# RMSNorm sum of squares: tile additions moved from TensorE to VectorE, with a new semaphore and a third staging buffer

A Trainium2 kernel in raw Bass, reviewed for correctness before it was run.

## The reference

~~~python
import math
import jax, jax.numpy as jnp
from jax import lax
import numpy as np
D_MODEL = 1024
BATCH = 1
SEQ = 512
DEPTH = 2
DEC_BATCH = 8
DEC_SEQ = 4
PAST_LEN = 1024
PAGE_SIZE = 128
N_BRANCH = 4
D_BR = D_MODEL // N_BRANCH
HEAD_DIM = 64
N_HEADS = D_BR // HEAD_DIM
CONV_W = 3
POOL_WINDOWS = (2, 4, 8, 16)
POOL_GROUP = D_BR // len(POOL_WINDOWS)
POOL_CTX = max(POOL_WINDOWS) - 1
RANK_W = D_MODEL // 16
RANK_A = D_MODEL // 16
RANK_G = D_MODEL // 8
D_CONV_IN = 3 * D_BR
D_RWKV_IN = 3 * D_BR + RANK_W + RANK_A + RANK_G
D_POOL_IN = D_BR
D_SB_IN = 3 * D_BR
D_IN = D_CONV_IN + D_RWKV_IN + D_POOL_IN + D_SB_IN
IN_SPLITS = (D_CONV_IN, D_CONV_IN + D_RWKV_IN, D_CONV_IN + D_RWKV_IN + D_POOL_IN)
RWKV_SPLITS = (D_BR, 2 * D_BR, 3 * D_BR, 3 * D_BR + RANK_W, 3 * D_BR + RANK_W + RANK_A)
D_FF = ((8 * D_MODEL // 3 + 127) // 128) * 128
N_MOD = 9
SB_BLOCK = 128
SB_BIAS_INIT = -8.0
EPS = 1e-6
LNX_EPS = 64e-5
kernel_name = 'hybrid_conv_rwkv7_pool_stickbreak_step'
def rmsnorm(x, g):
    xf = x.astype(jnp.float32)
    y = xf * lax.rsqrt(jnp.mean(xf * xf, axis=-1, keepdims=True) + EPS)
    return (y * g.astype(jnp.float32)).astype(x.dtype)
def heads(t):
    return t.reshape(t.shape[:-1] + (N_HEADS, HEAD_DIM)).astype(jnp.float32)
def swiglu(u, w_up, w_down):
    h = u @ w_up
    a, b = jnp.split(h, 2, axis=-1)
    return (jax.nn.silu(a) * b) @ w_down
def short_conv_mixer(p, conv_prev, conv_w):
    b_gate, c_gate, xv = jnp.split(p, 3, axis=-1)
    z = c_gate * xv
    z_ext = jnp.concatenate([conv_prev.astype(z.dtype), z], axis=1)
    T = z.shape[1]
    y = conv_w[0] * z_ext[:, 0:T]
    for i in range(1, CONV_W):
        y = y + conv_w[i] * z_ext[:, i:i + T]
    return b_gate * y, z_ext[:, -(CONV_W - 1):]
def rwkv7_mixer(p, shift_prev, wkv_prev, mu, w0, w_w2, a0, w_a2, w_g2, k_k, k_a, r_k, lnx_g, lnx_b):
    B, T, _ = p.shape
    p_prev = jnp.concatenate([shift_prev[:, None, :].astype(p.dtype), p[:, :-1]], axis=1)
    xs = p + (p_prev - p) * mu
    r, k, v, wd, ad, gd = jnp.split(xs, RWKV_SPLITS, axis=-1)
    w_log = -jax.nn.softplus(-(w0 + jnp.tanh(wd) @ w_w2)) - 0.5
    decay = jnp.exp(-jnp.exp(w_log.astype(jnp.float32)))
    a = jax.nn.sigmoid(a0 + ad @ w_a2)
    g = jax.nn.sigmoid(gd) @ w_g2
    kk = heads(k * k_k)
    kk = kk / jnp.maximum(jnp.sqrt(jnp.sum(kk * kk, axis=-1, keepdims=True)), 1e-12)
    k = k * (1.0 + (a - 1.0) * k_a)
    r_h, w_h, k_h, v_h, a_h = heads(r), heads(decay), heads(k), heads(v), heads(a)
    def step(S, inp):
        r_t, w_t, k_t, v_t, kk_t, a_t = inp
        sa = jnp.einsum('bhij,bhj->bhi', S, -kk_t)
        S = (S * w_t[:, :, None, :] + sa[..., None] * (kk_t * a_t)[:, :, None, :]
             + v_t[..., None] * k_t[:, :, None, :])
        return S, jnp.einsum('bhij,bhj->bhi', S, r_t)
    seq = tuple(jnp.moveaxis(t, 1, 0) for t in (r_h, w_h, k_h, v_h, kk, a_h))
    S_last, y = lax.scan(step, wkv_prev.astype(jnp.float32), seq)
    y = jnp.moveaxis(y, 0, 1)
    mean = jnp.mean(y, axis=-1, keepdims=True)
    var = jnp.mean(jnp.square(y - mean), axis=-1, keepdims=True)
    y = (y - mean) * lax.rsqrt(var + LNX_EPS) * heads(lnx_g) + heads(lnx_b)
    bonus = jnp.sum(r_h * k_h * heads(r_k), axis=-1, keepdims=True) * v_h
    out = (y + bonus).reshape(B, T, D_BR).astype(p.dtype) * g
    return out, p[:, -1], S_last
def pool_mixer(p, pool_prev, pos0, w_pool, pool_scale):
    B, T, _ = p.shape
    z_ext = jnp.concatenate([pool_prev.astype(p.dtype), p], axis=1).astype(jnp.float32)
    cs = jnp.concatenate([jnp.zeros((B, 1, D_BR), jnp.float32), jnp.cumsum(z_ext, axis=1)], axis=1)
    pos = pos0 + jnp.arange(T)
    outs = []
    for gi, w in enumerate(POOL_WINDOWS):
        sl = slice(gi * POOL_GROUP, (gi + 1) * POOL_GROUP)
        s = cs[:, POOL_CTX + 1:POOL_CTX + 1 + T, sl] - cs[:, POOL_CTX + 1 - w:POOL_CTX + 1 - w + T, sl]
        cnt = jnp.minimum(w, pos + 1).astype(jnp.float32)[None, :, None]
        outs.append(s / cnt - z_ext[:, POOL_CTX:, sl])
    d = jnp.stack(outs, axis=2).astype(p.dtype)
    y = jnp.einsum('btgc,gcd->btgd', d, w_pool).reshape(B, T, D_BR) * pool_scale
    return y, z_ext[:, -POOL_CTX:].astype(p.dtype)
def stick_breaking(q, k, v, qpos, kpos, sb_bias):
    z = jnp.einsum('bqhd,bkhd->bhqk', q.astype(jnp.float32), k.astype(jnp.float32)) * (HEAD_DIM ** -0.5)
    z = z + sb_bias.astype(jnp.float32)[None, :, None, None]
    causal = kpos[None, :] < qpos[:, None]
    log_keep = jnp.where(causal, jax.nn.log_sigmoid(-z), 0.0)
    after = lax.cumsum(log_keep, axis=3, reverse=True) - log_keep
    A = jnp.where(causal, jnp.exp(jax.nn.log_sigmoid(z) + after), 0.0)
    return jnp.einsum('bhqk,bkhd->bqhd', A, v.astype(jnp.float32)).astype(v.dtype)
def sb_attention(q, k_all, v_all, pos0, sb_bias):
    B, T, H, d = q.shape
    kpos = jnp.arange(k_all.shape[1])
    qpos = pos0 + jnp.arange(T)
    blk = SB_BLOCK if T % SB_BLOCK == 0 else T
    nb = T // blk
    qb = jnp.moveaxis(q.reshape(B, nb, blk, H, d), 1, 0)
    pb = qpos.reshape(nb, blk)
    o = lax.map(lambda args: stick_breaking(args[0], k_all, v_all, args[1], kpos, sb_bias), (qb, pb))
    return jnp.moveaxis(o, 0, 1).reshape(B, T, H * d)
def trunk_layer(l, x, c, pos0, k_past, v_past, conv_prev, shift_prev, wkv_prev, pool_prev, P):
    B, T, D = x.shape
    mod = (jax.nn.silu(c) @ P['ada_w'][l] + P['ada_b'][l]).reshape(B, N_MOD, D)
    sh1, sc1, g1, sh2, sc2, g2, sh3, sc3, g3 = [mod[:, i][:, None, :] for i in range(N_MOD)]
    ng = P['norm_g'][l]
    u = rmsnorm(x, ng[0]) * (1.0 + sc1) + sh1
    x = x + 0.5 * g1 * swiglu(u, P['w_ffn_up'][l, 0], P['w_ffn_down'][l, 0])
    u = rmsnorm(x, ng[1]) * (1.0 + sc2) + sh2
    proj = u @ P['w_in'][l]
    p_conv, p_rwkv, p_pool, p_sb = jnp.split(proj, IN_SPLITS, axis=-1)
    y_a, conv_new = short_conv_mixer(p_conv, conv_prev, P['conv_w'][l])
    y_b, shift_new, wkv_new = rwkv7_mixer(
        p_rwkv, shift_prev, wkv_prev, P['rwkv_mu'][l], P['rwkv_w0'][l], P['rwkv_w2'][l],
        P['rwkv_a0'][l], P['rwkv_a2'][l], P['rwkv_g2'][l], P['rwkv_k_k'][l], P['rwkv_k_a'][l],
        P['rwkv_r_k'][l], P['rwkv_lnx_g'][l], P['rwkv_lnx_b'][l])
    y_c, pool_new = pool_mixer(p_pool, pool_prev, pos0, P['pool_w'][l], P['pool_scale'][l])
    q, k, v = jnp.split(p_sb, 3, axis=-1)
    q = rmsnorm(q.reshape(B, T, N_HEADS, HEAD_DIM), P['q_norm_g'][l])
    k = rmsnorm(k.reshape(B, T, N_HEADS, HEAD_DIM), P['k_norm_g'][l])
    v = v.reshape(B, T, N_HEADS, HEAD_DIM)
    k_all = jnp.concatenate([k_past.astype(k.dtype), k], axis=1)
    v_all = jnp.concatenate([v_past.astype(v.dtype), v], axis=1)
    y_d = sb_attention(q, k_all, v_all, pos0, P['sb_bias'][l])
    merged = jnp.zeros_like(x)
    for i, y_i in enumerate((y_a, y_b, y_c, y_d)):
        merged = merged + jax.nn.sigmoid(u @ P['w_gate'][l, i]) * (y_i @ P['w_branch'][l, i])
    x = x + g2 * (merged @ P['w_out'][l])
    u = rmsnorm(x, ng[2]) * (1.0 + sc3) + sh3
    x = x + 0.5 * g3 * swiglu(u, P['w_ffn_up'][l, 1], P['w_ffn_down'][l, 1])
    return x, (k, v, conv_new, shift_new, wkv_new, pool_new)
def setup_inputs(seed: int = 0) -> dict:
    key = jax.random.key(seed)
    keys = list(jax.random.split(key, 48))
    f32 = jnp.float32
    L = DEPTH
    def nrm(shape, scale):
        return jax.random.normal(keys.pop(), shape, f32) * scale
    def near(shape, base):
        return base + nrm(shape, 0.02)
    n_pages = PAST_LEN // PAGE_SIZE
    n_used = DEC_BATCH * n_pages
    n_phys = (n_used * 5 + 3) // 4
    page_table = jax.random.permutation(keys.pop(), n_phys)[:n_used].reshape(DEC_BATCH, n_pages).astype(jnp.int32)
    return {
        'x_prompt': nrm((BATCH, SEQ, D_MODEL), 1.0),
        'x_sample': nrm((DEC_BATCH, DEC_SEQ, D_MODEL), 1.0),
        'c_prompt': nrm((BATCH, D_MODEL), 1.0),
        'c_sample': nrm((DEC_BATCH, D_MODEL), 1.0),
        'cache_k': nrm((L, n_phys, PAGE_SIZE, N_HEADS, HEAD_DIM), 1.0),
        'cache_v': nrm((L, n_phys, PAGE_SIZE, N_HEADS, HEAD_DIM), 1.0),
        'page_table': page_table,
        'state_conv': nrm((L, DEC_BATCH, CONV_W - 1, D_BR), 0.5),
        'state_shift': nrm((L, DEC_BATCH, D_RWKV_IN), 0.5),
        'state_wkv': nrm((L, DEC_BATCH, N_HEADS, HEAD_DIM, HEAD_DIM), 0.5),
        'state_pool': nrm((L, DEC_BATCH, POOL_CTX, D_BR), 0.5),
        'ada_w': nrm((L, D_MODEL, N_MOD * D_MODEL), 0.5 * D_MODEL ** -0.5),
        'ada_b': nrm((L, N_MOD * D_MODEL), 0.02),
        'norm_g': near((L, 3, D_MODEL), 1.0),
        'w_ffn_up': nrm((L, 2, D_MODEL, 2 * D_FF), D_MODEL ** -0.5),
        'w_ffn_down': nrm((L, 2, D_FF, D_MODEL), D_FF ** -0.5),
        'w_in': nrm((L, D_MODEL, D_IN), D_MODEL ** -0.5),
        'conv_w': nrm((L, CONV_W, D_BR), CONV_W ** -0.5),
        'rwkv_mu': jax.random.uniform(keys.pop(), (L, D_RWKV_IN), f32),
        'rwkv_w0': nrm((L, D_BR), 1.0),
        'rwkv_w2': nrm((L, RANK_W, D_BR), 0.1 * RANK_W ** -0.5),
        'rwkv_a0': nrm((L, D_BR), 0.1),
        'rwkv_a2': nrm((L, RANK_A, D_BR), RANK_A ** -0.5),
        'rwkv_g2': nrm((L, RANK_G, D_BR), RANK_G ** -0.5),
        'rwkv_k_k': near((L, D_BR), 0.85),
        'rwkv_k_a': near((L, D_BR), 1.0),
        'rwkv_r_k': nrm((L, D_BR), 0.1),
        'rwkv_lnx_g': near((L, D_BR), 1.0),
        'rwkv_lnx_b': nrm((L, D_BR), 0.02),
        'pool_w': nrm((L, len(POOL_WINDOWS), POOL_GROUP, POOL_GROUP), POOL_GROUP ** -0.5),
        'pool_scale': near((L, D_BR), 1.0),
        'q_norm_g': near((L, HEAD_DIM), 1.0),
        'k_norm_g': near((L, HEAD_DIM), 1.0),
        'sb_bias': SB_BIAS_INIT + nrm((L, N_HEADS), 0.5),
        'w_gate': nrm((L, N_BRANCH, D_MODEL, D_MODEL), D_MODEL ** -0.5),
        'w_branch': nrm((L, N_BRANCH, D_BR, D_MODEL), D_BR ** -0.5),
        'w_out': nrm((L, D_MODEL, D_MODEL), D_MODEL ** -0.5),
    }
def reference(x_prompt, x_sample, c_prompt, c_sample, cache_k, cache_v, page_table,
              state_conv, state_shift, state_wkv, state_pool,
              ada_w, ada_b, norm_g, w_ffn_up, w_ffn_down, w_in, conv_w,
              rwkv_mu, rwkv_w0, rwkv_w2, rwkv_a0, rwkv_a2, rwkv_g2, rwkv_k_k, rwkv_k_a, rwkv_r_k,
              rwkv_lnx_g, rwkv_lnx_b, pool_w, pool_scale, q_norm_g, k_norm_g, sb_bias,
              w_gate, w_branch, w_out):
    P = {'ada_w': ada_w, 'ada_b': ada_b, 'norm_g': norm_g, 'w_ffn_up': w_ffn_up,
         'w_ffn_down': w_ffn_down, 'w_in': w_in, 'conv_w': conv_w, 'rwkv_mu': rwkv_mu,
         'rwkv_w0': rwkv_w0, 'rwkv_w2': rwkv_w2, 'rwkv_a0': rwkv_a0, 'rwkv_a2': rwkv_a2,
         'rwkv_g2': rwkv_g2, 'rwkv_k_k': rwkv_k_k, 'rwkv_k_a': rwkv_k_a, 'rwkv_r_k': rwkv_r_k,
         'rwkv_lnx_g': rwkv_lnx_g, 'rwkv_lnx_b': rwkv_lnx_b, 'pool_w': pool_w,
         'pool_scale': pool_scale, 'q_norm_g': q_norm_g, 'k_norm_g': k_norm_g, 'sb_bias': sb_bias,
         'w_gate': w_gate, 'w_branch': w_branch, 'w_out': w_out}
    bp = x_prompt.shape[0]
    bs = x_sample.shape[0]
    n_pages = page_table.shape[1]
    past_len = n_pages * PAGE_SIZE
    dt = x_prompt.dtype
    hp, hs = x_prompt, x_sample
    new_p = [[] for _ in range(6)]
    new_s = [[] for _ in range(6)]
    for l in range(DEPTH):
        hp, st_p = trunk_layer(
            l, hp, c_prompt, 0,
            jnp.zeros((bp, 0, N_HEADS, HEAD_DIM), dt), jnp.zeros((bp, 0, N_HEADS, HEAD_DIM), dt),
            jnp.zeros((bp, CONV_W - 1, D_BR), dt), jnp.zeros((bp, D_RWKV_IN), dt),
            jnp.zeros((bp, N_HEADS, HEAD_DIM, HEAD_DIM), jnp.float32),
            jnp.zeros((bp, POOL_CTX, D_BR), dt), P)
        k_past = cache_k[l][page_table].reshape(bs, past_len, N_HEADS, HEAD_DIM)
        v_past = cache_v[l][page_table].reshape(bs, past_len, N_HEADS, HEAD_DIM)
        hs, st_s = trunk_layer(l, hs, c_sample, past_len, k_past, v_past, state_conv[l],
                               state_shift[l], state_wkv[l], state_pool[l], P)
        for lst, a in zip(new_p, st_p):
            lst.append(a)
        for lst, a in zip(new_s, st_s):
            lst.append(a)
    k_prompt, v_prompt, conv_prompt, shift_prompt, wkv_prompt, pool_prompt = [jnp.stack(a, axis=0) for a in new_p]
    k_sample, v_sample, conv_sample, shift_sample, wkv_sample, pool_sample = [jnp.stack(a, axis=0) for a in new_s]
    return (hp, hs, k_prompt, v_prompt, conv_prompt, shift_prompt, wkv_prompt, pool_prompt,
            k_sample, v_sample, conv_sample, shift_sample, wkv_sample, pool_sample)
_drawn_inputs = setup_inputs
def setup_inputs(seed=0):
    import zlib
    import numpy as np
    out = dict(_drawn_inputs(seed))
    spreads = {}
    factors = {'cache_k': 8.0,
     'cache_v': 8.0,
     'rwkv_w2': 4.05,
     'rwkv_k_k': 8.0,
     'rwkv_lnx_g': 8.0,
     'rwkv_lnx_b': 8.0,
     'pool_scale': 8.0,
     'q_norm_g': 8.0,
     'k_norm_g': 2.812,
     'sb_bias': 6.499}
    for name, (base, spread) in spreads.items():
        noise = np.random.default_rng([zlib.crc32(name.encode()), seed]).standard_normal(out[name].shape)
        drawn = base * np.exp(spread * noise) if base else spread * noise
        out[name] = __import__('jax').numpy.asarray(drawn.astype(out[name].dtype))
    for name, factor in factors.items():
        out[name] = (out[name] * factor).astype(out[name].dtype)
    return out
~~~

## The kernel before

This version passed the check below.

Parts that the change does not touch are left out, as marked.

~~~python
from contextlib import ExitStack
import numpy as np
import concourse.bass as bass
from concourse import mybir
F32 = mybir.dt.float32
I32 = mybir.dt.int32
ALU = mybir.AluOpType
ACT = mybir.ActivationFunctionType
P = 128
D_MODEL, DEPTH = 1024, 2
KT = D_MODEL // P
TP, NSEQ, TD = 512, 8, 4
TS = NSEQ * TD
T = TP + TS
HALF = T // 2
NTT = TP // P
D_BR, HD, NH = 256, 64, 4
FF = 2816
FT = FF // P
DOWN_K = FT // 2
D_IN = 2816
NIN = D_IN // P
PAGE, NPAGE, NPHYS = 128, 8, 80
CH = 64
EPS, LNX_EPS = 1e-6, 64e-5
WINDOWS = (2, 4, 8, 16)
CTX = 15
R = 4
PANEL = 2048
NEG = -1e30
P_CONV, P_POOL, P_RWKV, P_Q, P_K, P_V = 0, 6, 8, 16, 18, 20
IN_FROM = (8, 9, 10, 7, 0, 1, 2, 3, 4, 5, 6)
IN_ORDER = (8, 9, 10, 3, 0, 1, 2, 4, 5, 6, 7)
NBOTH = 7
# ... lines 35 to 37 left out
SCANM = S4U + 4 * TS
INVC = SCANM + T
SEQM = INVC + 32
BIAS = SEQM + NSEQ
NCST = BIAS + 3
def constants():
    c = np.zeros((P, NCST), np.float32)
    i, j = np.meshgrid(np.arange(P), np.arange(P), indexing="ij")
    def same(n):
        return i // n == j // n
    for at, m in ((IDENT, i == j), (ONES, i >= 0), (BLK, same(HD)), (TRI, i >= j), (CAUS, i < j),
                  (M16U, same(16) & (i < j)), (M16L, same(16) & (i > j)),
                  (E32L, same(32) & ~same(16) & (i > j)), (E64L, same(64) & ~same(32) & (i > j)),
# ... lines 51 to 69 left out
SCONV = PBD + 256
SSHIFT = SCONV + 2 * NSEQ * 2
SPOOL = SSHIFT + 8 * NSEQ
SWKV = SPOOL + 2 * NSEQ * CTX
NLP = SWKV + 2 * NSEQ * HD
SEG = {0: (0, 0, 512), 1: (1, 0, 384), 2: (2, 0, 256), 3: (1, 384, 128)}
OFF = {kt: 512 * b + c for kt, (b, c, _) in SEG.items()}
BRANCH_ORDER = (0, 2, 3, 1)
ADA_FIRST, ADA_IN = 8, 6
STAGES = [("ada", ADA_FIRST, ADA_FIRST), ("up0", 2 * FT, 2 * FT), ("down0", 16, 16),
# ... lines 80 to 87 left out
PARTS = _at
# ... lines 89 to 96 left out
LOADS = _cnt
# ... lines 98 to 115 left out
VEC_LINKS, ACT_LINKS, RW_LINKS = 117, 17, 5
# ... lines 117 to 121 left out
def build(nc, xT, cT, cst_d, lp_d, pages_d, w_ada, w_up, w_down, w_in, w_gate, w_branch, w_out,
          cache_d, o_y, o_k, o_v, o_conv, o_shift, o_wkv, o_pool):
    ctx = ExitStack()
    with ctx:
        def sb(name, shape, dt=F32):
            return ctx.enter_context(nc.sbuf_tensor(name, shape, dt))
        def signal(name, per_layer, credit=0, unit=1):
            return Signal(ctx.enter_context(nc.semaphore(name)), per_layer, credit, unit)
# ... lines 130 to 159 left out
        CR = 4 * 1024
        cache, at = carve(0, 4, 4, 256)
        sq, at1 = carve(at, 2, T)
        rs, at1 = carve(at1, T)
        gt, at1 = carve(at1, 2, T)
        ptmp, at1 = carve(at1, T)
        wsum1, at1 = carve(at1, 4, 4, P)
# ... lines 167 to 179 left out
        NZ = 1280
# ... lines 181 to 228 left out
        MrbT = wb[:, 1024:1536].rearrange("p (h n) -> p h n", h=4)
        MrkT = wb[:, 1536:2048].rearrange("p (h n) -> p h n", h=4)
        xtf = xt2.rearrange("p f n -> p (f n)")
        turned, vt, r0 = xtf[:, 0:512], xtf[:, 512:768], xtf[:, 768:1024]
        bptok, kptok = xtf[:, 0:256], xtf[:, 256:512]
        rtail = sb("rtail", [P, 3 * 256 + 4 + 16])
        sat = rtail[:, 0:256]
        sbd = rtail[:, 256:512].rearrange("p (f n) -> p f n", f=2)
        stmp = rtail[:, 512:768].rearrange("p (f n) -> p f n", f=2)
        pend = rtail[:, 768:772].rearrange("p (f n) -> p f n", f=2)
        pends = rtail[:, 772:788].rearrange("p (f n) -> p f n", f=2)
        wsum = (masked_room[:, :].rearrange("p (s k n) -> p s k n", s=4, k=4), wsum1)
        tsum = y[:, :, :].rearrange("p a (b n) -> p (a b) n", n=HALF).rearrange("p (s k) n -> p s k n", s=4)
        first_out, second_out, third_out = early[:, 0, :], early[:, 1, :], early[:, 2, :]
        gate1, gate2 = gt[:, 0, 0:HALF], gt[:, 0, HALF:T]
        c12, c21 = gt[:, 1, 0:HALF], gt[:, 1, HALF:T]
        ps = ctx.enter_context(nc.psum_tensor("ps", [P, 8, 512], F32))
        MODC = 480
        def pair(b):
            return ps[:, 2 * b:2 * b + 2, 0:HALF]
        def halves(v):
            return v.rearrange("p (a n) -> p a n", a=2)
        pause = sb("pause", [P, 64])
        paused = [0]
        def pause_col():
            paused[0] += 1
            return pause[:, paused[0] - 1:paused[0]]
        def settled(bank=None):
            if bank is None:
                nc.vector.memset(pause_col(), 0.0)
            else:
                nc.tensor.matmul(ps[:, bank, 0:1], cst[:, ONES:ONES + P], cst[:, 0:1], start=True, stop=True)
        def next_bank(q):
            return 4 * ((q + 1) % 2) + 3
        def kept(j, c):
            if j < NBOTH:
                return (in_dve if c else in_act), j + 1
# ... lines 266 to 269 left out
            return v.rearrange("p (s t) -> p s t", s=NSEQ)
        def over(v, n):
            return v.unsqueeze(2).to_broadcast([v.shape[0], v.shape[1], n])
        def across(v, n):
            return v.unsqueeze(1).to_broadcast([v.shape[0], n, v.shape[1]])
        loaded = [signal(f"panel_loaded{s}", LOADS[s], unit=16) for s in range(R)]
        lp_loaded = signal("params_loaded", 1, unit=16)
        start_loaded = signal("start_loaded", 0, unit=16)
        pages_loaded = signal("pages_loaded", 0, unit=16)
        cache_loaded = [signal(f"cache_loaded{s}", 8 * 4, unit=16) for s in range(4)]
        stored = signal("states_stored", 3, credit=16, unit=16)
        kv_stored = signal("kv_stored", 2, unit=16)
        wkv_stored = signal("wkv_stored", 3, credit=16, unit=16)
        y_stored = signal("y_stored", 0, unit=16)
        part = signal("part_done", PARTS, credit=1)
        mod_done = signal("mod_tiles", 36, credit=4)
        csil_done = signal("csil_done", 0)
        sq_done = signal("squares", 24)
        sum_done = signal("square_sums", 24)
        rt_done = signal("roots", 3)
        un_done = signal("normed", 24)
        up_done = signal("u_prompt", 24)
        us_done = signal("u_sample", 3)
        t_sums = signal("token_sums", 2 * 4)
        w_sums = signal("weight_sums", 2 * FT * 4)
        wi_pe = signal("up_products", 2 * FT * 7)
        wi_act = signal("up_scalar", 2 * FT * 3)
        wi_dve = signal("up_vector", 2 * FT * 6)
        h_done = signal("hidden", 2 * FT, credit=2)
        x_done = signal("x_tiles", 24, credit=2)
        in_act = signal("proj_act", 22 - NBOTH, credit=2)
        in_dve = signal("proj_dve", NBOTH, credit=2)
        gate_done = signal("gate_sigmoid", 8)
        merge_done = signal("merged", 8, credit=2)
        fill_gate = signal("half_gates", 48, credit=1)
        fill_sum = signal("half_merged", 48, credit=1)
        so_ready = signal("states_staged", 3)
# ... lines 307 to 326 left out
        RW_PE, RW_DVE, RW_ACT = 10 + 2 * 3 + 1, 8 + 2 * 2 + 1, 6 + 2
# ... lines 328 to 343 left out
        def _(sp_):
# ... lines 345 to 348 left out
            def source(stage, l, i, s):
# ... lines 350 to 356 left out
                if stage == "in":
                    if i < 2 * ADA_IN and i % 2:
                        return w_ada[l * 36 + (ADA_FIRST + FT + i // 2)]
                    return w_in[l * 11 + (i // 2 if i < 2 * ADA_IN else i - ADA_IN)]
# ... lines 361 to 366 left out
                return srcs[stage][l * per + (i + f * n)]
            for l in range(DEPTH):
                sp_.wait_ge(mix_done.sem, mix_done.upto(l, 0))
                sp_.wait_ge(wkv_stored.sem, wkv_stored.upto(l, 0))
                sp_.dma_start(lp[:, :], lp_d[l]).then_inc(lp_loaded.sem, 16)
                prev = [None] * R
                for stage, n, _ in STAGES:
                    def load(i, s, wait):
                        width = (DOWN_K * P if stage.startswith("down") else
                                 512 if stage.startswith("gate") and s % 2 else PANEL)
                        sp_.wait_ge(part.sem, wait)
                        sp_.dma_start(ring[:, s, 0:width], source(stage, l, i, s))\
                            .then_inc(loaded[s].sem, 16)
                    slots = 2 if stage == "gate_d" else R
                    by_turn = stage == "up0" or stage.startswith("gate")
                    for i in range(n):
                        slot = i % slots
                        before = prev[slot] if i < slots else last_part(stage, i - slots)
                        load(i // slots if by_turn else i, slot, part.upto(l, before or 0))
                    for slot in range(slots):
                        prev[slot] = last_part(stage, (n - 1 - slot) // slots * slots + slot)
            sp_.wait_ge(x_done.sem, x_done.upto(DEPTH, 0))
            sp_.dma_start(o_y, x[:, :, :]).then_inc(y_stored.sem, 16)
            sp_.wait_ge(y_stored.sem, 16)
            sp_.wait_ge(stored.sem, stored.upto(DEPTH, 0))
            sp_.wait_ge(kv_stored.sem, kv_stored.upto(DEPTH, 0))
            sp_.wait_ge(wkv_stored.sem, wkv_stored.upto(DEPTH, 0))
        @block.gpsimd
        def _(pool):
            pool.dma_start(pages[:, :], pages_d).then_inc(pages_loaded.sem, 16)
            pool.wait_ge(pages_loaded.sem, 16)
            for l in range(DEPTH):
                def cache_loads(first, last):
                    for n in range(first, last):
                        kv, turn, s = n // 16, n // 4 % 4, n % 4
                        pool.wait_ge(cache_used.sem, cache_used.upto(l, n - 3))
                        for pg in range(4):
# ... lines 404 to 406 left out
                            dst = cache[:, s, pg, :]
                            pool.dma_start(dst, cache_d[kv * (DEPTH * NPHYS) + l * NPHYS + page])\
                                .then_inc(cache_loaded[s].sem, 16)
                def weight_sums(f):
                    for q in range(FT):
# ... lines 412 to 415 left out
                        pool.wait_ge(loaded[slot].sem, loaded[slot].upto(l, LOAD0[f"up{f}"][slot] + place // R + 1))
                        if l or unit >= 2:
                            pool.wait_ge(wi_pe.sem, wi_pe.upto(l, 7 * (unit - 2) + 7))
                        nc.gpsimd.tensor_tensor(sums[:, 0], a21, a22, ALU.add).then_inc(w_sums.sem, 1)
# ... lines 420 to 426 left out
                cache_loads(4, 32)
                weight_sums(1)
        @block.tensor
        def _(pe_):
            def mm(out, lhsT, rhs, start=True, stop=True, skip=False):
                return nc.tensor.matmul(out, lhsT, rhs, start=start, stop=stop, skip_group_check=skip)
            def cmat(at, n=P, rows=P):
                return cst[0:rows, at:at + n]
            def tile(b, w, c0, rhs, k0=0, nk=KT, ks=256, first=True, last=True):
                for k in range(nk):
                    for hf in range(2):
                        m = mm(ps[:, 2 * b + hf, 0:HALF], w[:, k * ks + c0:k * ks + c0 + P],
                               rhs[:, k0 + k, hf * HALF:hf * HALF + HALF],
                               start=first and k == 0, stop=last and k == nk - 1)
                return m
            def panel(l, stage, it, s, turn=0):
                pe_.wait_ge(loaded[s].sem, loaded[s].upto(l, LOAD0[stage][s] + turn + 1 + it))
            def sum_squares(l, n):
                for k in range(KT):
                    pe_.wait_ge(sq_done.sem, sq_done.upto(l, 8 * n + k + 1))
                    for hf in range(2):
                        m = mm(ps[:, 6 + hf, 0:HALF], cmat(ONES), sq[:, k % 2, hf * HALF:hf * HALF + HALF],
                               start=k == 0, stop=k == KT - 1)
                    m.then_inc(sum_done.sem, 1)
            def wait_u(l, n):
                pe_.wait_ge(up_done.sem, up_done.upto(l, 8 * n + 8))
                pe_.wait_ge(us_done.sem, us_done.upto(l, n + 1))
            def modulation(s, bank):
                for c in range(2):
                    for k in range(KT):
                        m = mm(ps[:, bank, MODC + c * 9:MODC + c * 9 + 9],
                               ring[:, s, k * 256 + c * P:k * 256 + c * P + P], csil[:, k, :],
                               start=k == 0, stop=k == KT - 1)
                m.then_inc(part.sem, 1)
            def ffn(l, f):
                sum_squares(l, 2 * f)
                wait_u(l, 2 * f)
                def product(bank, w, v, first, frees=False):
                    for k in range(4):
                        m = mm(ps[:, bank, 0:HALF], w(k), v(k), start=first and k == 0, stop=k == 3, skip=True)
                        if frees and k == 0:
                            m.then_inc(part.sem, 1)
                    m.then_inc(wi_pe.sem, 1)
# ... lines 470 to 512 left out
                with pe_.Fori(0, KT // 2) as it:
                    for b in range(2):
                        pe_.wait_ge(x_done.sem, x_done.upto(l, 16 * f + b - 1 + it * 2))
                        for hf in range(2):
                            panel(l, f"down{f}", it, 2 * b + hf)
                            tile(b, ring[:, 2 * b + hf, :], 0, hid, DOWN_K * hf, DOWN_K, P,
                                 first=hf == 0, last=hf == 1).then_inc(part.sem, 1)
            pe_.wait_ge(start_loaded.sem, 48)
            pe_.wait_ge(csil_done.sem, 1)
            for l in range(DEPTH):
                pe_.wait_ge(x_done.sem, x_done.upto(l, 0))
                settled(7)
# ... lines 525 to 532 left out
                for j in range(11):
                    place = in_place(j)[0]
                    panel(l, "in", 0, place % R, place // R)
                    for c in range(2):
                        g, n = kept(j - 2, c) if j >= 2 else (in_dve if c else in_act, j - 1)
                        pe_.wait_ge(g.sem, g.upto(l, n))
                        if c and 0 < j <= ADA_IN:
                            pe_.wait_ge(mod_done.sem, mod_done.upto(l, ADA_FIRST + FT + j))
                        tile((2 * j + c) % 4, ring[:, place % R, :], c * P, u).then_inc(part.sem, 1)
# ... lines 542 to 547 left out
                for i in range(4):
                    m = tile(i, cmat(BLK), 0, sqk, i, 1)
                m.then_inc(qk_sum.sem, 1)
                pe_.wait_ge(pool_in.sem, pool_in.upto(l, 1))
# ... lines 552 to 555 left out
                for tt in range(4):
                    for ft in range(2):
                        nc.tensor.transpose(ps[:, tt // 2, (tt % 2) * 256 + ft * P:(tt % 2) * 256 + ft * P + P],
                                            proj[:, P_V + ft, tt * P:tt * P + P], cmat(IDENT))
                for ft in range(2):
                    m = nc.tensor.transpose(ps[0:TS, 2, ft * P:ft * P + P], proj[:, P_V + ft, TP:T],
                                            cmat(IDENT))
                m.then_inc(vt_pe.sem, 1)
                pe_.wait_ge(vt_act.sem, vt_act.upto(l, 1))
# ... lines 565 to 567 left out
                def fill(stage, f, a, b, it=0):
                    first, y0, step = (0, 4 * (f // 16), 0) if stage == "gate_ac" else (32, 6, 4)
                    pair_, c, hf = f // 4, f // 2 % 2, f % 2
                    sg = 2 * pair_ % R
                    cols = slice(hf * HALF, hf * HALF + HALF)
                    for j in range(a, b):
                        gate = j < KT
                        if j in (0, KT) and f % 4 == 0:
                            panel(l, stage, it, sg + j // KT, 2 * pair_ // R)
                        if j == 0:
# ... lines 578 to 587 left out
                def scores(h):
# ... lines 589 to 594 left out
                    for n in range(4 * h, 4 * h + 4):
                        s, hf = n // 2, n % 2
                        pe_.wait_ge(cache_loaded[n % 4].sem, cache_loaded[n % 4].upto(l, 4 * (n // 4 + 1)))
                        for pg in range(4):
                            for f2 in range(2):
                                o = ps[:, 6 + hf, pg * P + f2 * 64:pg * P + f2 * 64 + 64]\
                                    .rearrange("p (h q) -> p h q", h=2)[:, :, s * TD:s * TD + TD]
                                m = mm(o, cache[:, n % 4, pg, f2 * P:f2 * P + P],
# ... lines 603 to 605 left out
                for h in range(NH):
                    po = HD * (h % 2)
                    pe_.wait_ge(at_dve.sem, at_dve.upto(l, 3 * h + 2))
                    for kt in (3, 2, 1, 0):
                        b, c0, w = SEG[kt]
                        o0 = OFF[kt]
                        for k2 in range(NTT - 1, kt, -1):
                            w2 = SEG[k2][2]
                            mm(ps[:, b, c0 + w - w2:c0 + w], cmat(ONES), sp[:, OFF[k2]:OFF[k2] + w2],
                               start=k2 == NTT - 1, stop=False, skip=True)
                        m = mm(ps[:, b, c0:c0 + w], cmat(TRI), sp[:, o0:o0 + w], start=kt == NTT - 1,
                               skip=True)
                    m.then_inc(at_pe.sem, 1)
# ... lines 619 to 639 left out
                for b in range(2):
                    n = 4 if b == 0 else 3
                    mm(ps[:, 2 + b, :], cmat(TRI), sp[:, b * 512:b * 512 + 512], stop=False, skip=True)
                    mm(ps[:, 2 + b, 0:n * P], cmat(ONES), rd[:, 4 * b:4 * b + n, :], start=False, stop=False,
                       skip=True)
                    mm(ps[:, 2 + b, :], cmat(ONES), across(spn[:, :], 4), start=False, skip=True)
                m = mm(ps[0:TS, 0, 0:P], cst[:, TRI:TRI + TS], spn[:, :])
                m.then_inc(de_pe.sem, 1)
# ... lines 648 to 653 left out
                for n in range(16):
                    s, hf = n // 2, n % 2
                    pe_.wait_ge(cache_loaded[n % 4].sem, cache_loaded[n % 4].upto(l, 16 + 4 * (n // 4 + 1)))
                    for pg in range(4):
# ... lines 658 to 679 left out
                for ft in range(2):
                    m = tile(2 + ft, cmat(BLK), 0, bon, ft, 1)
                m.then_inc(rp_pe.sem, 1)
                pe_.wait_ge(rp_dve.sem, rp_dve.upto(l, 4))
                for ft in range(2):
                    m = tile(2 + ft, cmat(BLK), 0, bon, ft, 1)
                m.then_inc(rp_pe.sem, 1)
                def heads(b, lhsT, rhs, n=P, rows=P):
# ... lines 688 to 695 left out
                with pe_.Fori(0, NTT) as tt:
# ... lines 697 to 705 left out
                    for ft in range(2):
                        nc.tensor.transpose(ps[:, 7, ft * P:ft * P + P], Bp[:, ft, :], cmat(IDENT))
                        nc.tensor.transpose(ps[:, 7, 256 + ft * P:256 + ft * P + P], Kp[:, ft, :], cmat(IDENT))
                    for ft in range(2):
                        m = nc.tensor.transpose(ps[:, 6, ft * P:ft * P + P], stmp[:, ft, :], cmat(IDENT))
                    m.then_inc(rw_pe.sem, 1)
                    fill("gate_d", 0, 0, 3, tt)
# ... lines 713 to 733 left out
                    for q, (ET, xa) in enumerate(((ET32, MF), (E64, ME))):
# ... lines 735 to 737 left out
                        for h in range(NH):
                            m = nc.tensor.transpose(ps[:, 1, h * P:h * P + P], xa[:, h, :], cmat(IDENT))
                        m.then_inc(rw_pe.sem, 1)
                        fill("gate_d", 1, 8 if q else 3, 10 if q else 5, tt)
# ... lines 742 to 744 left out
                    for c in range(2):
# ... lines 746 to 754 left out
                        for ft in range(2):
                            mm(ps[:, 6, 256 + ft * P + q0:256 + ft * P + q0 + CH], sbd[:, ft, :], Rt[:, ft, rows],
                               start=c == 0 and ft == 0, stop=False, skip=True)
                        fill("gate_d", 3 if c else 2, 4, 7, tt)
                        pe_.wait_ge(rw_act.sem, tile_act(7 + c))
# ... lines 760 to 787 left out
                for ft in range(2):
                    nc.tensor.transpose(ps[0:TS, 5, ft * P:ft * P + P], Bp[:, ft, 0:TS], cmat(IDENT))
                    nc.tensor.transpose(ps[0:TS, 5, 256 + ft * P:256 + ft * P + P], Kp[:, ft, 0:TS],
                                        cmat(IDENT))
                for ft in range(2):
                    m = nc.tensor.transpose(ps[0:TS, 6, ft * P:ft * P + P], v_[:, ft, TP:T], cmat(IDENT))
                m.then_inc(rs_pe.sem, 1)
                pe_.wait_ge(rs_dve.sem, rs_dve.upto(l, 2))
# ... lines 796 to 798 left out
                def by_seq(b, rhs, first):
                    for h in range(NH):
                        ft, po = h // 2, HD * (h % 2)
                        for s in range(NSEQ):
                            m = mm(ps[po:po + HD, b, ft * TS + s * TD:ft * TS + s * TD + TD],
                                   lp[:, SWKV + (ft * NSEQ + s) * HD:SWKV + (ft * NSEQ + s) * HD + HD],
                                   rhs[:, h, s * TD:s * TD + TD], start=first and h < 2 and s == 0,
                                   stop=False, skip=True)
                    return m
# ... lines 808 to 816 left out
                for ft in range(2):
                    m = nc.tensor.transpose(ps[0:TS, 2, ft * P:ft * P + P], stmp[:, ft, 0:TS], cmat(IDENT))
                m.then_inc(rs_pe.sem, 1)
                pe_.wait_ge(rs_dve.sem, rs_dve.upto(l, 4))
# ... lines 821 to 841 left out
                for n in range(2):
                    pe_.wait_ge(gn_dve.sem, gn_dve.upto(l, n + 1))
                    for ft in range(2):
                        m = tile(ft, cmat(BLK), 0, yb if n == 0 else e2, ft, 1)
                    m.then_inc(gn_pe.sem, 1)
                pe_.wait_ge(mix_done.sem, mix_done.upto(l, 1))
# ... lines 848 to 859 left out
                for s in range(4):
                    panel(l, "out", 0, s)
                    for c in range(2):
                        pe_.wait_ge(x_done.sem, x_done.upto(l, 8 + 2 * s + c - 1))
                        tile(c, ring[:, s, :], c * P, merged).then_inc(part.sem, 1)
                ffn(l, 1)
        @block.scalar
        def _(act):
            own = [0]
            def link(layer, ins):
                own[0] += 1
                ins.then_inc(act_own.sem, 1)
                act.wait_ge(act_own.sem, act_own.upto(layer, own[0]))
            def f(out, in_, func, **kw):
                return nc.scalar.activation(out, in_, func, **kw)
            def norm(l, n):
                for k in range(KT):
                    act.wait_ge(x_done.sem, x_done.upto(l, 8 * n - 7 + k if n else 0))
                    if k >= 2:
                        act.wait_ge(sum_done.sem, sum_done.upto(l, 8 * n + k - 1))
                    f(sq[:, k % 2, :], x[:, k, :], ACT.Square).then_inc(sq_done.sem, 1)
                act.wait_ge(sum_done.sem, sum_done.upto(l, 8 * n + 8))
                link(l, f(halves(rs[:, :]), pair(3), ACT.Ln, scale=1.0 / D_MODEL, bias=cst[:, BIAS:BIAS + 1]))
                f(rs[:, :], rs[:, :], ACT.Exp, scale=-0.5).then_inc(rt_done.sem, 1)
                for k in range(KT):
                    act.wait_ge(un_done.sem, un_done.upto(l, 8 * n + k + 1))
                    f(u[:, k, 0:TP], u[:, k, 0:TP], ACT.Identity, scale=mod_a[:, 8 * n + k, 0:1],
                      bias=mod[:, 24 * n + k, 0:1]).then_inc(up_done.sem, 1)
            def ffn(l, n):
                norm(l, 2 * n)
                for q in range(FT):
                    unit, bx = n * FT + q, 3 * (q % 2)
                    act.wait_ge(wi_pe.sem, wi_pe.upto(l, 7 * unit + 1))
                    if q:
                        act.wait_ge(wi_dve.sem, wi_dve.upto(l, 6 * (unit - 1) + 4))
                    f(first_out, ps[:, bx, 0:HALF], ACT.Copy).then_inc(wi_act.sem, 1)
                    act.wait_ge(wi_pe.sem, wi_pe.upto(l, 7 * unit + 3))
                    act.wait_ge(h_done.sem, h_done.upto(l, unit))
                    f(gate1, ps[:, bx, 0:HALF], ACT.Silu).then_inc(wi_act.sem, 1)
                    act.wait_ge(wi_dve.sem, wi_dve.upto(l, 6 * unit + 5))
                    f(gate2, c12, ACT.Silu).then_inc(wi_act.sem, 1)
            act.wait_ge(start_loaded.sem, 48)
            f(csil[:, :, :], csil[:, :, :], ACT.Silu).then_inc(csil_done.sem, 1)
            for l in range(DEPTH):
                own[0] = 0
                ffn(l, 0)
                norm(l, 1)
                for j in range(11):
# ... lines 908 to 911 left out
                    if j == 3:
                        act.wait_ge(in_act.sem, in_act.upto(l, 2))
                        act.wait_ge(in_dve.sem, in_dve.upto(l, 2))
                        f(sqk[:, :, :], proj[:, P_Q:P_Q + 4, :], ACT.Square).then_inc(qk_sq.sem, 1)
                act.wait_ge(qk_sum.sem, qk_sum.upto(l, 1))
                for i in range(4):
# ... lines 918 to 1033 left out
                with act.Fori(0, 2) as g:
                    for q in range(4):
                        act.wait_ge(part.sem, part.upto(l, PART0["gate_b"] + 2 * q + 1 + g * 8))
                        f(halves(gt[:, q % 2, :]), pair(2 * (q % 2)), ACT.Sigmoid).then_inc(gate_done.sem, 1)
                ffn(l, 1)
                assert own[0] == ACT_LINKS, ("ACT_LINKS", own[0])
        @block.vector
        def _(dve):
            V = nc.vector
            own = [0]
            def link(layer, ins):
                own[0] = own[0] + 1
                ins.then_inc(vec.sem, 1)
                dve.wait_ge(vec.sem, vec.upto(layer, own[0]))
            def tt_(out, a, b, op):
                return V.tensor_tensor(out, a, b, op)
            def stt(out, a, s, b, op0, op1):
                return V.scalar_tensor_tensor(out=out, in0=a, scalar=s, in1=b, op0=op0, op1=op1)
            def ts(out, a, s1, op0, s2=None, op1=ALU.bypass):
                return V.tensor_scalar(out, a, s1, s2, op0, op1)
            MUL, ADD, SUB, MAX = ALU.mult, ALU.add, ALU.subtract, ALU.max
            def norm(l, n):
                dve.wait_ge(rt_done.sem, rt_done.upto(l, n + 1))
                for k in range(KT):
                    tt_(u[:, k, :], x[:, k, :], rs[:, :], MUL).then_inc(un_done.sem, 1)
                dve.wait_ge(un_done.sem, un_done.upto(l, 8 * n + 8))
                us = u[:, :, TP:T].rearrange("p k (s t) -> p k s t", s=NSEQ)
                def by_seq(v):
                    return v.unsqueeze(3).to_broadcast([P, KT, NSEQ, TD])
                link(l, tt_(us, us, by_seq(mod_a[:, 8 * n:8 * n + 8, 1:9]), MUL))
                tt_(us, us, by_seq(mod[:, 24 * n:24 * n + 8, 1:9]), ADD).then_inc(us_done.sem, 1)
            def residual(l, m, b, gate):
                g = gate + m
                stt(x[:, m, 0:HALF], ps[:, 2 * b, 0:HALF], mod[:, g, 0:1], x[:, m, 0:HALF], MUL, ADD)
                stt(x[:, m, HALF:TP], ps[:, 2 * b + 1, 0:TP - HALF], mod[:, g, 0:1], x[:, m, HALF:TP], MUL, ADD)
                room = ptmp[:, m * TS:m * TS + TS]
                link(l, tt_(seqs(room), seqs(ps[:, 2 * b + 1, TP - HALF:HALF]),
                            over(mod[:, g, 1:9], TD), MUL))
                tt_(x[:, m, TP:T], x[:, m, TP:T], room, ADD).then_inc(x_done.sem, 1)
            def keep_modulation(l, p, n, bank, it=0, step=0):
                dve.wait_ge(part.sem, part.upto(l, p + it * (3 * step if p > PART0["up0"] else step)))
# ... lines 1075 to 1110 left out
                    own_done(2)
                    tt_(third_out, third_out, ps[:, bz, 0:HALF], ADD).then_inc(wi_dve.sem, 1)
                    products(6)
                    tt_(c21, first_out, ps[:, by, 0:HALF], ADD).then_inc(wi_dve.sem, 1)
                    products(7)
                    tt_(c12, second_out, ps[:, bz, 0:HALF], ADD).then_inc(wi_dve.sem, 1)
                    own_done(4)
                    scalar(2)
                    tt_(hid[:, q, 0:HALF], gate1, c21, MUL).then_inc(wi_dve.sem, 1)
                    scalar(3)
                    tt_(hid[:, q, HALF:T], gate2, third_out, MUL).then_inc(h_done.sem, 1)
                    if n == 0:
                        keep_modulation(l, PART0["up0"] + 2 * q + 2, ADA_FIRST + q, 6 + q % 2)
                if n == 0:
                    modulation_factors(l, ADA_FIRST + FT, (1,), (16,))
                for m in range(KT):
                    dve.wait_ge(part.sem, part.upto(l, PART0[f"down{n}"] + 2 * m + 2))
                    residual(l, m, m % 2, 16 if n == 0 else 64)
            def conv(l):
                b_, c_, xv = proj[:, 0:2, :], proj[:, 2:4, :], proj[:, 4:6, :]
                def smp(v):
                    return v[:, :, TP:T].rearrange("p f (s t) -> p f s t", s=NSEQ)
                V.memset(zc[:, :, 0:2], 0.0)
                V.tensor_copy(zs[:, :, :, 0:2], lp[:, SCONV:SCONV + 32].rearrange("p (f s t) -> p f s t",
                                                                                   f=2, s=NSEQ))
                tt_(zc[:, :, 2:TP + 2], c_[:, :, 0:TP], xv[:, :, 0:TP], MUL)
                link(l, tt_(zs[:, :, :, 2:6], smp(c_), smp(xv), MUL))
                V.tensor_copy(so_conv[:, :, 0:2], zc[:, :, TP:TP + 2])
                V.tensor_copy(so_conv[:, :, 2:18].rearrange("p f (s t) -> p f s t", s=NSEQ),
                              zs[:, :, :, 4:6]).then_inc(so_ready.sem, 1)
                for tap in range(3):
                    for ft in range(2):
                        w = col(CW + 2 * tap + ft)
                        yp, ys = y[:, ft, 0:TP], seqs(y[:, ft, TP:T])
                        zp_, zs_ = zc[:, ft, tap:tap + TP], zs[:, ft, :, tap:tap + TD]
                        if tap == 0:
                            ts(yp, zp_, w, MUL)
# ... lines 1148 to 1197 left out
            def fill_merge(l, stage, f, it=0, link=link):
                first, step = (0, 0) if stage == "gate_ac" else (32, 4)
                sig, prod = (sig_ac, prod_ac) if stage == "gate_ac" else (sig_d, prod_d)
                m, hf = f // 2 % KT, f % 2
                dst = merged[:, m + it * 2, hf * HALF:hf * HALF + HALF]
                dve.wait_ge(part.sem, part.upto(l, PART0[stage] + 2 * f + 2 + it * 8))
                dve.wait_ge(fill_gate.sem, fill_gate.upto(l, first + f + 1 + it * step))
                o = dst if stage == "gate_ac" and f < 16 else prod
                ins = tt_(o, sig[:, f % 2, :], ps[:, 5, 0:HALF], MUL)
                if o is prod:
# ... lines 1208 to 1465 left out
            for l in range(DEPTH):
# ... lines 1467 to 1497 left out
                rwkv_tiles(l)
                rwkv_sample(l)
                group_norm(l)
                first = own[0]
                settled()
                with dve.Fori(0, 2) as g:
                    own[0] = first + g * 4
                    for q in range(4):
                        dve.wait_ge(part.sem, part.upto(l, PART0["gate_b"] + 2 * q + 2 + g * 8))
                        dve.wait_ge(gate_done.sem, gate_done.upto(l, q + 1 + g * 4))
                        mt = merged[:, q + g * 4, :]
                        dve.wait_ge(merge_done.sem, merge_done.upto(l, q + g * 4))
                        link(l, tt_(halves(ptmp[:, :]), halves(gt[:, q % 2, :]), pair(2 * (q % 2) + 1), MUL))
                        tt_(mt, mt, ptmp[:, :], ADD).then_inc(merge_done.sem, 1)
                own[0] = first + 2 * 4
                for m in range(KT):
                    dve.wait_ge(part.sem, part.upto(l, PART0["out"] + m + 1))
                    residual(l, m, m % 2, 40)
                ffn(l, 1)
                assert own[0] == VEC_LINKS, ("VEC_LINKS", own[0])
def kernel(**a):
    import concourse.bacc as bacc
    from concourse.bass_utils import run_bass_kernel_spmd
    a = {k: np.asarray(v) for k, v in a.items()}
    L = DEPTH
    def c(v):
        return np.ascontiguousarray(v)
    def feat(v):
        v = v.reshape(v.shape[:-1] + (-1, P))
        return np.moveaxis(v, (-1, -2), (0, 1))
    tokens = np.concatenate([a["x_prompt"][0], a["x_sample"].reshape(TS, D_MODEL)], 0)
    cond = np.concatenate([a["c_prompt"], a["c_sample"]], 0)
    packs = []
    for l in range(L):
        vecs = [a["ada_b"][l], a["norm_g"][l].reshape(-1), a["rwkv_mu"][l], a["conv_w"][l].reshape(-1),
                a["rwkv_w0"][l], a["rwkv_a0"][l], a["rwkv_k_k"][l], a["rwkv_k_a"][l], a["rwkv_r_k"][l],
                a["rwkv_lnx_g"][l], a["rwkv_lnx_b"][l], a["pool_scale"][l],
                np.tile(a["q_norm_g"][l], 2), np.tile(a["k_norm_g"][l], 2)]
# ... lines 1536 to 1566 left out
    ins = [nc.dram_tensor(k, v.shape, mybir.dt.from_np(v.dtype), kind="ExternalInput").ap()
           for k, v in arrays.items()]
    outp = [nc.dram_tensor(k, s, F32, kind="ExternalOutput").ap() for k, s in outs.items()]
# ... lines 1570 to 1588 left out
~~~

## The change

Each norm used to send all eight squared tiles through ones-matmuls on TensorE. Now VectorE folds squares 1 to 6 into square 0 as ScalarE produces them, so TensorE needs only two passes, one over the folded tile and one over tile 7. The additions are interleaved with the residual updates that produce the tiles, so that they overlap the preceding stage. `gt[:, 0]` serves as a third staging buffer, a new signal `sq_sum` orders the additions, and `sum_done` drops to one increment per norm.

~~~diff
--- before.py
+++ after.py
@@ -243,8 +243,10 @@
         gate1, gate2 = gt[:, 0, 0:HALF], gt[:, 0, HALF:T]
         c12, c21 = gt[:, 1, 0:HALF], gt[:, 1, HALF:T]
         ps = ctx.enter_context(nc.psum_tensor("ps", [P, 8, 512], F32))
         MODC = 480
+        def squares(k):
+            return sq[:, 0, :] if k == 0 else sq[:, 1, :] if k % 2 else gt[:, 0, :]
         def pair(b):
             return ps[:, 2 * b:2 * b + 2, 0:HALF]
         def halves(v):
             return v.rearrange("p (a n) -> p a n", a=2)
@@ -284,9 +286,10 @@
         part = signal("part_done", PARTS, credit=1)
         mod_done = signal("mod_tiles", 36, credit=4)
         csil_done = signal("csil_done", 0)
         sq_done = signal("squares", 24)
-        sum_done = signal("square_sums", 24)
+        sq_sum = signal("squares_added", 3 * 6)
+        sum_done = signal("square_sums", 3)
         rt_done = signal("roots", 3)
         un_done = signal("normed", 24)
         up_done = signal("u_prompt", 24)
         us_done = signal("u_sample", 3)
@@ -441,14 +444,18 @@
                 return m
             def panel(l, stage, it, s, turn=0):
                 pe_.wait_ge(loaded[s].sem, loaded[s].upto(l, LOAD0[stage][s] + turn + 1 + it))
             def sum_squares(l, n):
-                for k in range(KT):
-                    pe_.wait_ge(sq_done.sem, sq_done.upto(l, 8 * n + k + 1))
+                for last in range(2):
+                    if last:
+                        pe_.wait_ge(sq_done.sem, sq_done.upto(l, 8 * n + 8))
+                    else:
+                        pe_.wait_ge(sq_sum.sem, sq_sum.upto(l, 6 * n + 6))
                     for hf in range(2):
-                        m = mm(ps[:, 6 + hf, 0:HALF], cmat(ONES), sq[:, k % 2, hf * HALF:hf * HALF + HALF],
-                               start=k == 0, stop=k == KT - 1)
-                    m.then_inc(sum_done.sem, 1)
+                        m = mm(ps[:, 6 + hf, 0:HALF], cmat(ONES),
+                               squares(7 if last else 0)[:, hf * HALF:hf * HALF + HALF],
+                               start=not last, stop=last == 1)
+                m.then_inc(sum_done.sem, 1)
             def wait_u(l, n):
                 pe_.wait_ge(up_done.sem, up_done.upto(l, 8 * n + 8))
                 pe_.wait_ge(us_done.sem, us_done.upto(l, n + 1))
             def modulation(s, bank):
@@ -874,12 +881,14 @@
                 return nc.scalar.activation(out, in_, func, **kw)
             def norm(l, n):
                 for k in range(KT):
                     act.wait_ge(x_done.sem, x_done.upto(l, 8 * n - 7 + k if n else 0))
-                    if k >= 2:
-                        act.wait_ge(sum_done.sem, sum_done.upto(l, 8 * n + k - 1))
-                    f(sq[:, k % 2, :], x[:, k, :], ACT.Square).then_inc(sq_done.sem, 1)
-                act.wait_ge(sum_done.sem, sum_done.upto(l, 8 * n + 8))
+                    if k == 0 and (l or n):
+                        act.wait_ge(sum_done.sem, sum_done.upto(l, n))
+                    if k >= 3:
+                        act.wait_ge(sq_sum.sem, sq_sum.upto(l, 6 * n + k - 2))
+                    f(squares(k), x[:, k, :], ACT.Square).then_inc(sq_done.sem, 1)
+                act.wait_ge(sum_done.sem, sum_done.upto(l, n + 1))
                 link(l, f(halves(rs[:, :]), pair(3), ACT.Ln, scale=1.0 / D_MODEL, bias=cst[:, BIAS:BIAS + 1]))
                 f(rs[:, :], rs[:, :], ACT.Exp, scale=-0.5).then_inc(rt_done.sem, 1)
                 for k in range(KT):
                     act.wait_ge(un_done.sem, un_done.upto(l, 8 * n + k + 1))
@@ -1051,9 +1060,17 @@
                 return V.scalar_tensor_tensor(out=out, in0=a, scalar=s, in1=b, op0=op0, op1=op1)
             def ts(out, a, s1, op0, s2=None, op1=ALU.bypass):
                 return V.tensor_scalar(out, a, s1, s2, op0, op1)
             MUL, ADD, SUB, MAX = ALU.mult, ALU.add, ALU.subtract, ALU.max
+            def add_squares(l, n, k):
+                dve.wait_ge(sq_done.sem, sq_done.upto(l, 8 * n + k + 1))
+                if k > 1:
+                    dve.wait_ge(sq_sum.sem, sq_sum.upto(l, 6 * n + k - 1))
+                tt_(squares(0), squares(0), squares(k), ADD).then_inc(sq_sum.sem, 1)
             def norm(l, n):
+                if l == 0 and n == 0:
+                    for k in range(1, 7):
+                        add_squares(l, n, k)
                 dve.wait_ge(rt_done.sem, rt_done.upto(l, n + 1))
                 for k in range(KT):
                     tt_(u[:, k, :], x[:, k, :], rs[:, :], MUL).then_inc(un_done.sem, 1)
                 dve.wait_ge(un_done.sem, un_done.upto(l, 8 * n + 8))
@@ -1125,8 +1142,10 @@
                     modulation_factors(l, ADA_FIRST + FT, (1,), (16,))
                 for m in range(KT):
                     dve.wait_ge(part.sem, part.upto(l, PART0[f"down{n}"] + 2 * m + 2))
                     residual(l, m, m % 2, 16 if n == 0 else 64)
+                    if (n == 0 or l + 1 < DEPTH) and 2 <= m < KT:
+                        add_squares(l + n, 1 - n, m - 1)
             def conv(l):
                 b_, c_, xv = proj[:, 0:2, :], proj[:, 2:4, :], proj[:, 4:6, :]
                 def smp(v):
                     return v[:, :, TP:T].rearrange("p f (s t) -> p f s t", s=NSEQ)
@@ -1512,8 +1531,10 @@
                 own[0] = first + 2 * 4
                 for m in range(KT):
                     dve.wait_ge(part.sem, part.upto(l, PART0["out"] + m + 1))
                     residual(l, m, m % 2, 40)
+                    if 2 <= m:
+                        add_squares(l, 2, m - 1)
                 ffn(l, 1)
                 assert own[0] == VEC_LINKS, ("VEC_LINKS", own[0])
 def kernel(**a):
     import concourse.bacc as bacc
~~~

## The check

The check is the build for the chip, then a run in the instruction-level simulator with its race detector on. The run must end, and the outputs must be finite and agree with the reference within bounds. The ways it can end:

A. it passes
B. a data race: two accesses to the same memory (SBUF, PSUM or DRAM) that nothing orders, a PSUM bank conflict among them
C. a semaphore race: a wait that different increments can meet, or an increment or clear that is not ordered with a wait and can change what the wait sees
D. deadlock or hang: instructions wait on each other for ever, whether the build finds the cycle, the simulator stops, or the run times out
E. NaN or inf turns up in an output or on the way
F. wrong values: finite, but they differ from the reference by more than the check allows
G. a read of memory that was never written or still holds another tile's data, or an access out of bounds
H. the build refuses the kernel: no space, an operand or instruction that the hardware rules do not allow, or a check of the builder such as low-precision accumulation
I. the chip stops the program with an error

## The review, before the run

**Staging buffers.** `squares(k)` maps 0 to `sq[:, 0]`, odd k to `sq[:, 1]`, and 2, 4, 6 to `gt[:, 0]`.
- ScalarE overwrites a slot at k >= 3 after `sq_sum.upto(l, 6 * n + k - 2)`. That is the addition that read square k-2 from the same slot. Safe.
- Squares 0 and 1 overwrite what TensorE read in the norm before. `sum_done.upto(l, n)` at k == 0 covers both. Safe.

**`gt[:, 0]` against gates.** VectorE's last reads of `gate1` and `gate2` write `hid`, which the down products consume before any residual can run. The `gate_b` reads are linked and precede the out residuals. ScalarE's x_done wait therefore covers both, and `gate1` is rewritten only after `sum_done`. Safe.

**Accumulator `squares(0)`.** `add_squares` waits for `8 * n + k + 1` squares and, for k > 1, for its own previous addition. TensorE waits for `6 * n + 6` additions, then for `8 * n + 8` squares. Safe.

**PSUM banks 6 and 7.** `start=not last` and `stop=last == 1` form one group per bank, over columns 0 to 271. Modulation columns start at 480, and TensorE's order is unchanged. Safe.

**Counts.** Six additions and one sum per norm match `3 * 6` and `3`. No link is added, so `VEC_LINKS` holds. The fp32 sum is only regrouped.

**Progress, norm by norm.** VectorE now waits for ScalarE in the middle of a residual loop, so ScalarE must be able to square tile m-1 before VectorE finishes the loop.
- norm(0, 0): x is preloaded and the additions precede the `rt_done` wait. It runs.
- norm(l, 1), fed by down0: after `residual` m=2, VectorE needs squares 0 and 1. ScalarE's wait is `8 * n - 7 + k`, so it needs 1 and 2 x tiles, and three exist. The loop runs to m=7.
- norm(l, 2), fed by the out stage: the waits are 9 + k, and the same reasoning holds.
- norm(1, 0), fed by down1 of layer 0: the new condition `(n == 0 or l + 1 < DEPTH)` is true for l=0, n=1. It calls `add_squares(l + n, 1 - n, m - 1)`, which is `add_squares(1, 0, 1)` at m=2.

That last case is the least trustworthy place. VectorE waits for `sq_done.upto(1, 2)`, which is 24 + 2 = 26 squares. Layer 0 supplies 24, so ScalarE must run k=0 and k=1 of norm(1, 0).

ScalarE's wait there is the unchanged line `act.wait_ge(x_done.sem, x_done.upto(l, 8 * n - 7 + k if n else 0))`. The conditional covers the whole expression, so n=0 gives `upto(1, 0)`, meaning all 24 x tiles of layer 0. The final output store uses `x_done.upto(DEPTH, 0)` in the same sense, so the credit of 2 does not relax it.

When VectorE stops, it has signalled 8 (down0) + 8 (out) + 3 (m = 0, 1, 2) = 19 tiles. With the credit the semaphore is at 21, and ScalarE needs 26. The five missing tiles are m = 3 to 7, which lie behind VectorE's wait in its own program.

The result is a cycle. VectorE waits for square 1 of the next layer, and ScalarE waits for residuals that VectorE has not reached. TensorE cannot break it: its down1 loop needs `x_done.upto(0, 20)` for tile 5 and stops too. No other engine increments `sq_done` or `x_done`.

The old code survived the coarse wait because VectorE finished all eight residuals without needing any square. A per-tile wait of k - 7 for l > 0 would have been required.

Nothing in layer 0 before this point looks like a race or a refused operand. The additions are plain fp32 SBUF `tensor_tensor` instructions over all 128 partitions.

Chances: A 3%, B 3%, C 1%, D 91%, E 0.5%, F 0.5%, G 0.5%, H 0.5%, I 0%.

Forecast: D.

## The result

The version deadlocked.

~~~text
DeadlockException: Deadlock detected!
simulate(): machine quiescent with 10 timeline(s) still parked — deadlock:
  core 0 I-15255: parked on SemWait { wait: SyncWait { sync_type: semaphore, id: 131, ant_name: Some("x_tiles"), wait_mode: sem_ge_imm, wait_value: Some(26), wait_reg: None }, receive_overhead_ns: 4 }
  core 0 I-17900: parked on SemWait { wait: SyncWait { sync_type: semaphore, id: 118, ant_name: Some("squares"), wait_mode: sem_ge_imm, wait_value: Some(26), wait_reg: None }, receive_overhead_ns: 7 }
  core 0 I-17902: parked on DeviceAcquire { device: Engine { engine: DVE, component: WAIT_STAGE }, role: OTHER, parts: DeviceParts { mask: 65535, mode: 0 } }
  core 0 I-17903: parked on DeviceAcquire { device: Engine { engine: DVE, component: WAIT_STAGE }, role: OTHER, parts: DeviceParts { mask: 65535, mode: 0 } }
  core 0 I-17904: parked on DeviceAcquire { device: Engine { engine: DVE, component: WAIT_STAGE }, role: OTHER, parts: DeviceParts { mask: 65535, mode: 0 } }
  core 0 I-17906: parked on DeviceAcquire { device: Engine { engine: DVE, component: WAIT_STAGE }, role: OTHER, parts: DeviceParts { mask: 65535, mode: 0 } }
  core 0 I-17908: parked on DeviceAcquire { device: Engine { engine: DVE, component: WAIT_STAGE }, role: OTHER, parts: DeviceParts { mask: 65535, mode: 0 } }
  core 0 I-20368: parked on SemWait { wait: SyncWait { sync_type: semaphore, id: 131, ant_name: Some("x_tiles"), wait_mode: sem_ge_reg, wait_value: None, wait_reg: Some("PE_tmp_9894") }, receive_overhead_ns: 12 }
  core 0 I-3270: parked on SemWait { wait: SyncWait { sync_type: semaphore, id: 100, ant_name: Some("panel_loaded0"), wait_mode: sem_ge_imm, wait_value: Some(736), wait_reg: None }, receive_overhead_ns: 8 }
  core 0 I-373: parked on SemWait { wait: SyncWait { sync_type: semaphore, id: 115, ant_name: Some("part_done"), wait_mode: sem_ge_imm, wait_value: Some(250), wait_reg: None }, receive_overhead_ns: 0 }
  Core 0: DVE waits for ACT, ACT waits for DVE.
  The program has branches, so an instruction said to be still to come may never run.
  Core 0: DVE is stuck at I-17900 (TensorTensor, kernel.py:1058): squares (Sem118) is 24 and must be >= 26. ACT I-15256 (Activation, kernel.py:881) would add 1, but comes 1 instruction after I-15255, where ACT is stuck; 23 more instructions would add to it.
  Core 0: ACT is stuck at I-15255 (EventSemaphore, just before kernel.py:881): x_tiles (Sem131) is 21 and must be >= 26. DVE I-17906 (TensorTensor, kernel.py:1058) would add 1, but comes 4 instructions after I-17900, where DVE is stuck; 28 more instructions would add to it.
[cut]
~~~

## The repair

A later version passed the same check. Against the failing version:

~~~diff
--- before.py
+++ after.py
@@ -875,19 +875,19 @@
             own = [0]
             def link(layer, ins):
                 own[0] += 1
                 ins.then_inc(act_own.sem, 1)
                 act.wait_ge(act_own.sem, act_own.upto(layer, own[0]))
             def f(out, in_, func, **kw):
                 return nc.scalar.activation(out, in_, func, **kw)
             def norm(l, n):
                 for k in range(KT):
-                    act.wait_ge(x_done.sem, x_done.upto(l, 8 * n - 7 + k if n else 0))
+                    act.wait_ge(x_done.sem, x_done.upto(l, 8 * n - 7 + k if n or l else 0))
                     if k == 0 and (l or n):
                         act.wait_ge(sum_done.sem, sum_done.upto(l, n))
                     if k >= 3:
                         act.wait_ge(sq_sum.sem, sq_sum.upto(l, 6 * n + k - 2))
                     f(squares(k), x[:, k, :], ACT.Square).then_inc(sq_done.sem, 1)
                 act.wait_ge(sum_done.sem, sum_done.upto(l, n + 1))
                 link(l, f(halves(rs[:, :]), pair(3), ACT.Ln, scale=1.0 / D_MODEL, bias=cst[:, BIAS:BIAS + 1]))
                 f(rs[:, :], rs[:, :], ACT.Exp, scale=-0.5).then_inc(rt_done.sem, 1)
                 for k in range(KT):
~~~

## Why

**The fault.** The change adds a wait inside the down1 loop of VectorE, and an old wait on ScalarE is too coarse for it. The new call sits in the residual loop of `ffn`:

`if (n == 0 or l + 1 < DEPTH) and 2 <= m < KT:`
`add_squares(l + n, 1 - n, m - 1)`

With l=0 and n=1 this is `add_squares(1, 0, m - 1)`. The matching ScalarE line, which the change left as it was, is

`act.wait_ge(x_done.sem, x_done.upto(l, 8 * n - 7 + k if n else 0))`

For n=0 the conditional yields 0 for every k, so norm(1, 0) asks for all 24 tiles of layer 0 before its first square.

**Code order on each engine.**
- VectorE: residuals m=0, 1, 2, then the wait in `add_squares(1, 0, 1)`, then the residuals m=3 to 7, which signal x_done.
- ScalarE: the wait for 26 on x_done, then the first Square of norm(1, 0), which signals sq_done.

Each engine's wait stands in front of the increments that the other engine needs.

**The numbers.**
- The addition waits for `sq_done.upto(l, 8 * n + k + 1)`, which is 24 + 2 = 26. Layer 0 gives 3 × 8 = 24. The tool says squares "is 24 and must be >= 26".
- ScalarE needs 24 tiles plus the credit of 2, which is 26. VectorE has signalled 8 for down0, 8 for out and 3 in down1, so the semaphore stands at 2 + 19 = 21. The tool says x_tiles "is 21 and must be >= 26".
- The next x_done increment is I-17906, "4 instructions after I-17900". That fits the residual of m=3: two `stt`, the linked `tt_`, and the `tt_` that increments.
- The tool's "28 more" is the 4 tiles left in down1 plus 24 in layer 1. Its "23 more" is the rest of layer 1's 24 squares.

TensorE is parked on x_tiles as well. Its threshold is in a register and is not printed. By the code, the first value above 21 is 22, at it=2 and b=1, tile 5 of down1. This follows from the cycle and is not part of it. The waits on panel_loaded0 and part_done are not in the cycle that the tool names either.

Before the change the coarse wait did no harm, because VectorE finished all eight residuals before it waited for anything that depended on a square of norm(1, 0).

**The repair.** The condition becomes `if n or l else 0`; it is the only line that differs. For l=1 and n=0 the argument is k - 7, so the thresholds are 24 - 7 + k + 2 = 19 + k. At m=2 the semaphore holds 21, so squares 0 and 1 (19 and 20) can run, sq_done reaches 26 and the addition proceeds.

In general, the addition at m needs square m - 1, which needs 18 + m on x_done, and 19 + m is there. From k=3 on, square m - 1 also needs m - 3 additions, and m - 2 are already issued. No cycle is left.

This is a cure. Tile k is still read only after its own residual has signalled, as in norms 1 and 2, and the later version passed the same check. For l=0 and n=0 the value stays 0, as it should, since no residual comes before that norm.

The new staging buffer, `sq_sum`, and the two-pass `sum_squares` stay as they were in the failing version.

The evidence does not say whether the change made the kernel faster.

## On a chip

The chip would very probably hang too: the Trainium skill, in "Trainium Architecture — The Big Picture", gives each engine its own instruction stream, synchronised only through semaphores, and these two waits can never both be met. "Debugging Trainium Hangs" names an unsatisfiable set of semaphore waits as a cause of hangs. No chip run is shown.

## The review in hindsight

The review was right, and its numbers match the tool: 24 against 26 on the squares, 21 against 26 on the tiles.

The step that decided it was to instantiate the new call for every norm that it feeds. Norms (l, 1) and (l, 2) pass, because their ScalarE wait follows k. Of the norms whose additions stand in a residual loop, only norm(1, 0) falls into the `else 0` branch. The review then read the precedence of the conditional correctly: "The conditional covers the whole expression, so n=0 gives `upto(1, 0)`".

It also explained why the same wait was harmless before, which kept an unchanged line from being taken as proven.

One flaw is real but small. The review says a per-tile wait "would have been required". The repair did take that form, but making the additions for norm(1, 0) only after the residual loop should also break the cycle (not run).

## What to carry to other kernels

When work that consumes another engine's output moves up into the loop that feeds that engine, check again every wait on the producing side, unchanged lines included. A wait for "the whole previous layer" is harmless only while the engine it waits on can finish that layer without anything that lies behind that wait. Instantiate the new call for every layer and index, above all the one that crosses a layer boundary or takes a special branch such as `else 0`. At each new wait, write down the semaphore's value there and the value the other engine needs, and see on which side of the wait the missing increments lie.
